# A change to a kernel

A Trainium2 kernel in raw Bass. Each change is traced through the code before it is run; then its result is given, and at the end why.

## The inputs

From the reference program:

~~~python
D_MODEL = 1024
BATCH = 1
SEQ = 512
DEPTH = 1
EPS = 1e-6
CHUNK = 128
SSD_INNER = D_MODEL
SSD_HEADDIM = 64
SSD_HEADS = SSD_INNER // SSD_HEADDIM
SSD_GROUPS = 2
SSD_STATE = 128
SSD_CONV = 4
SSD_CONV_DIM = SSD_INNER + 2 * SSD_GROUPS * SSD_STATE
LRU_WIDTH = D_MODEL
LRU_BLOCKS = 4
LRU_BLOCK = LRU_WIDTH // LRU_BLOCKS
LRU_CONV = 4
LRU_C = 8.0
RET_HEADS = 4
RET_QK_DIM = D_MODEL // (2 * RET_HEADS)
RET_V_DIM = D_MODEL // RET_HEADS
RET_WIDTH = RET_HEADS * RET_V_DIM
ROPE_BASE = 10000.0
FFN_DIM = 3 * D_MODEL
FFN_CONV = 3
N_BRANCHES = 3
IN_SPLITS = (SSD_INNER, SSD_CONV_DIM, SSD_HEADS, LRU_WIDTH, LRU_WIDTH,
             RET_HEADS * RET_QK_DIM, RET_HEADS * RET_QK_DIM, RET_WIDTH, RET_WIDTH,
             N_BRANCHES * D_MODEL)
IN_PROJ_DIM = sum(IN_SPLITS)
DEPTH_2 = 2
N_A_LAYERS = DEPTH_2 // 2
N_B_LAYERS = DEPTH_2 - N_A_LAYERS
D_FF = 2816
FFN_HALF = 0.5
MEM_TOKENS = 256
MEM_HEADS = 4
MEM_HEAD_DIM = 64
MEM_WIDTH = MEM_HEADS * MEM_HEAD_DIM
def setup_inputs(seed=0):
    out = dict(first_inputs(seed))
    for name, value in second_inputs(seed + 1).items():
        if name != "x":
            out[name + "_2"] = value
    return out
def setup_inputs(seed=0):
    import zlib
    import numpy as np
    out = dict(_drawn_inputs(seed))
    spreads = {}
    factors = {'ssd_conv_b': 2.708,
     'ssd_norm': 3.94,
     'lru_b_a': 8.0,
     'lru_b_i': 8.0,
     'norm_ffn': 2.726,
     'ffn_conv_b': 3.8,
     'mem_norm_g_2': 8.0,
     'g_mem_q_2': 8.0,
     'g_mem_k_2': 8.0,
     'g_q_lora_2': 8.0,
     'g_q_nope_2': 8.0,
     'g_q_rope_2': 8.0,
     'kv_norm_g_2': 8.0,
     'g_ckv_2': 8.0,
     'g_k_nope_2': 8.0,
     'g_k_rope_2': 8.0}
    for name, (base, spread) in spreads.items():
        noise = np.random.default_rng([zlib.crc32(name.encode()), seed]).standard_normal(out[name].shape)
        drawn = base * np.exp(spread * noise) if base else spread * noise
        out[name] = __import__('jax').numpy.asarray(drawn.astype(out[name].dtype))
    for name, factor in factors.items():
        out[name] = (out[name] * factor).astype(out[name].dtype)
    return out
~~~

## The kernel

This version passes the check below. Parts that the changes do not touch are left out, as marked.

~~~python
from contextlib import ExitStack
import numpy as np
import concourse.bass as bass
from concourse import mybir
F32 = mybir.dt.float32
F32R = mybir.dt.float32r
I32 = mybir.dt.int32
ALU = mybir.AluOpType
ACT = mybir.ActivationFunctionType
AX = mybir.AxisListType
P = 128
S = 512
D = 1024
DT = D // P
# ... lines 15 to 27 left out
MEM, MEM_HEADS, MEM_D = 256, 4, 64
# ... lines 29 to 136 left out
def build(nc, A, out):
    with ExitStack() as ctx:
# ... lines 139 to 203 left out
        with ExitStack() as two:
# ... lines 205 to 209 left out
            with ExitStack() as m:
# ... lines 211 to 213 left out
                with ExitStack() as a:
                    cat_hi = sb(a, "cat_hi", [P, DT, S], F32R)
                    cat_lo = sb(a, "cat_lo", [P, DT, S], F32R)
                    mem_x = sb(a, "mem_x", [P, DT, MEM])
# ... lines 218 to 266 left out
        gain_loaded = sem("gain_loaded")
# ... lines 268 to 279 left out
        side_loaded = sem("side_loaded")
        out_stored = sem("out_stored")
# ... lines 282 to 331 left out
        mem_squared = sem("mem_squared")
# ... lines 333 to 346 left out
        mem_sems = attention_sems("mem")
# ... lines 348 to 358 left out
        TURNED, OUTS = (AUX + 2, AUX + 3), (AUX, AUX + 1)
        def score_bank(at_step, side):
            return SCORES[at_step % 2][side]
        def out_tiles(a, k):
            return (a.pair(k),) if a is mem_pairs else (2 * a.pair(k), 2 * a.pair(k) + 1)
        def out_bank(tile):
            return ps[:, OUTS[tile % 2]]
        FIRST_SCORES, FIRST_TURNED, FIRST_OUT = (ps[:, AUX + 1], ps[:, AUX + 2]), ps[:, AUX + 3], ps[:, AUX]
        def by_head(r):
            return ROUNDS[r][0][1].isdigit()
        def round_width(r):
            return P if by_head(r) else 2 * P
        def square_of(r, j):
            return (2, 3, 6)[j] if r == 0 else 3 * (r % 2) + j
        IDENT, ONES = mat["ident"], mat["ones"]
        eps_col = small[:, 160:161]
        whole = [(5, 0), (6, 0), (7, 0), (6, WIDTH[1])]
        def bank(t):
            return ps[:, t % BANKS]
        def lru_bank(b, m):
            return ps[:, AUX + m] if m < 4 else ps[:, (2 * b + m) % BANKS]
        def spread_bank(hd):
            return ps[:, AUX + hd % 2] if hd >= 2 else bank(ST["ssd_y"].t + 2 + hd)
        def vcol(name, c, i=None, step=0):
            return col(vec, VCOL[name] + c, i, step)
        CV = {"lru_x": 0, "xbc": 8, "f1_in": 20}
        GATES = {"f1_in": 12, "s0a_in": 36, "s0b_in": 58, "s1a_in0": 80, "s1a_in": 84, "s1b_in": 102}
        EARLY = {name: 3 for name in ("f1_in", "s0a_in", "s0b_in", "s1a_in0", "s1b_in")}
        def repeat(eng, name, group, body, steps=None, peel=False, cut=None):
            times = ST[name].tiles // group
            tail = int(ST[name].n + ST[name].panels == PANELS)
            edges = [int(peel), *([cut] if cut else []), times - tail]
            if peel:
                body(None, 0)
            for head, end in zip(edges, edges[1:]):
                loops = end - head
                pair = 2 if loops % 2 == 0 else 1
                if loops == pair:
                    for k in range(pair):
                        body(None, head + k)
                    continue
                with eng.Fori(0, loops // pair) as j:
                    i = j * pair if pair > 1 else j
                    if steps:
                        steps[0].enter(i, steps[1], pair)
                    for k in range(pair):
                        body(i, head + k)
                if steps:
                    steps[0].leave(loops)
            if tail:
                body(None, times - 1)
        def lows(n, cols=slice(0, KB * P)):
            return w_lo[:, n % RAW, cols]
        def lo_of(n):
            return lo_by_pool if split_by_pool(n) else lo_ready
        block = ctx.enter_context(nc.Block())
        @block.sync
        def _(sp):
            wst = A["wstream"]
            sp.dma_start(vec[:, 0:DT], A["vec"][:, 0:DT]).then_inc(gain_loaded, 16)
            sp.dma_start(raw[:, 0], wst[0]).then_inc(w_loaded[0], 16)
            for j in range(DT // 2):
                sp.dma_start(x[:, 2 * j:2 * j + 2], A["x"][:, 2 * j:2 * j + 2]).then_inc(x_loaded[j], 16)
            sp.dma_start(raw[:, 1], wst[1]).then_inc(w_loaded[1], 16)
            sp.dma_start(mats[:, 0:2], A["mats"][:, 0:2]).then_inc(ones_loaded, 16)
            sp.dma_start(mats[:, 2:], A["mats"][:, 2:]).then_inc(const_loaded, 16)
            sp.dma_start(vec[:, DT:], A["vec"][:, DT:]).then_inc(const_loaded, 16)
            for n in range(2, RAW):
                sp.dma_start(raw[:, n], wst[n]).then_inc(w_loaded[n], 16)
            def load(n, i=None):
                sp.wait_ge(panel_done, at(n + 1, i, RAW))
                src = wst[n + RAW] if i is None else wst[bass.ds(i * RAW + (n + RAW), 1)].rearrange("a p n -> (a p) n")
                sp.dma_start(raw[:, n % RAW], src).then_inc(w_loaded[n % RAW], 16)
            rounds = (PANELS - RAW) // RAW
            with sp.Fori(0, rounds) as i:
                for n in range(RAW):
                    load(n, i)
            for n in range(rounds * RAW, PANELS - RAW):
                load(n)
            last = ST["s1b_out"]
            for t in range(DT):
                sp.wait_ge(posted, last.s + t + 1)
                sp.dma_start(out[:, t], x[:, t]).then_inc(out_stored, 16)
            sp.wait_ge(out_stored, 16 * DT)
        @block.gpsimd
        def _(pool):
            def split_run(run):
                first, last = POOL_RUNS[run]
                def one(n, i=None):
                    pool.wait_ge(hi_ready, at(n + 1, i, RAW))
                    nc.gpsimd.tensor_tensor(lows(n), raw[:, n % RAW], w_hi[:, n % HL].bitcast(F32), ALU.subtract)\
                        .then_inc(lo_by_pool, 1)
                def beside(n):
                    rows, lows = SMALL_PANELS[n]
                    cols = slice(lows, lows + rows)
                    by_tile = lambda ap: ap.rearrange("p (k c) -> p k c", c=P)[:, :, cols]
                    pool.wait_ge(hi_ready, n + 1)
                    nc.gpsimd.tensor_tensor(by_tile(w_hi[:, n % HL]), by_tile(raw[:, n % RAW]),
                                            by_tile(w_hi[:, n % HL]).bitcast(F32), ALU.subtract).then_inc(lo_by_pool, 1)
                def plain(first, last):
                    whole = (last - first + 1) // RAW
                    if whole > 1:
                        with pool.Fori(0, whole) as i:
                            for n in range(first, first + RAW):
                                one(n, i)
                        first += whole * RAW
                    for n in range(first, last + 1):
                        one(n)
                for n in SMALL_PANELS:
                    if first <= n <= last:
                        plain(first, n - 1)
                        beside(n)
                        first = n + 1
                plain(first, last)
            split_run("first")
            pool.wait_ge(posted, ST["br0"].s + 8)
            pool.dma_start(rope_r[:], A["rope_r"]).then_inc(side_loaded, 16)
            pool.wait_ge(side_loaded, 16)
            pool.dma_start(tmp[:], A["ret_decay"]).then_inc(side_loaded, 16)
            pool.wait_ge(side_loaded, 32)
            for c in range(DT):
                pool.wait_ge(posted, ST["br2"].s + c + 1)
# ... lines 481 to 487 stand in the diff
            pool.dma_start(krope[:, 0].bitcast(I32), A["positions"].to_broadcast([P, S])).then_inc(side_loaded, 16)
            split_run("s1a")
            pool.wait_ge(posted, ST["s1a_out"].s + 8)
            pool.wait_ge(side_loaded, 64)
            pool.dma_start(mem_x1[:], A["mem"]).then_inc(side_loaded, 16)
            pool.wait_ge(side_loaded, 80)
            split_run("mla")
            split_run("uq")
            split_run("wo1")
        @block.tensor
        def _(pe):
            aux = [0]
            norms = [0]
            hs = [0]
            late = [0]
            def three(dst, hi_w, lo_w, hi_x, lo_x, first, last):
                nc.tensor.matmul(dst, hi_w, hi_x, start=first, stop=False)
                nc.tensor.matmul(dst, hi_w, lo_x, start=False, stop=False)
                return nc.tensor.matmul(dst, lo_w, hi_x, start=False, stop=last)
            def blocks(n, k):
                sl = slice(k * P, (k + 1) * P)
                return w_hi[:, n % HL, sl], lows(n, sl)
            def bank_free(t, i=None, step=0):
                if t >= BANKS:
                    pe.wait_ge(drained, at(t - BANKS + 1, i, step))
            def tile_part(n, t, hi, lo, part, parts, ktiles, i=None, nstep=0, tstep=0, ready=None, cols=S, more=None,
                          between=None, order=None):
                if n == 0:
                    pe.wait_ge(head_lo, 1)
                else:
                    pe.wait_ge(lo_of(n), at(split_count(n), i, nstep))
                if part == 0:
                    bank_free(t, i, tstep)
                ks = order or range(part * KB, min(part * KB + KB, ktiles))
                end = order[-1] if order else ktiles - 1
                for k in ks:
                    if between and k == between[0]:
                        between[1]()
                    if n == 0 and P * k == HEAD:
                        pe.wait_ge(lo_of(n), 1)
                    if ready:
                        pe.wait_ge(ready[0], ready[1](k))
                    if more and more[1](k):
                        pe.wait_ge(more[0], more[1](k))
                    mm = three(bank(t)[:, 0:cols], *blocks(n, k - part * KB), hi[:, k], lo[:, k],
                               k == 0, k == end)
                mm.then_inc(panel_done, 1)
            def small_tile(n, t, hi, lo, ready=None):
                pe.wait_ge(lo_of(n), split_count(n))
                bank_free(t)
                for k in range(KB):
                    if ready:
                        pe.wait_ge(ready[0], ready[1](k))
                    both = w_hi[:, n % HL, k * P:(k + 1) * P]
                    nc.tensor.matmul(bank(t), both, hi[:, k], start=k == 0, stop=False)
                    mm = nc.tensor.matmul(bank(t), both, lo[:, k], start=False, stop=k == KB - 1)
                mm.then_inc(panel_done, 1)
            def gemm(name, hi, lo, ready=None, ktiles=KB, groups=None, in_second=None, more=None,
                     between=None, order=None, during=None):
                st, parts = ST[name], -(-ktiles // KB)
                def body(i, o):
                    first = i is not None or o == 0
                    for b in range(4):
                        for part in range(parts):
                            start = first and b == 0
                            if during:
                                during(4 * o + b, part)
                            tile_part(st.n + (4 * o + b) * parts + part, st.t + 4 * o + b, hi, lo, part, parts, ktiles,
                                      i, 4 * parts, 4, ready if start else None, more=more if start else None,
                                      between=between if start else (KB // 2, in_second) if in_second and i is None and o == 0 and b == 1
                                      else None, order=order if start else None)
                if groups is None:
                    repeat(pe, name, 4, body, peel=in_second is not None)
                for o in groups or ():
                    body(None, o)
            def h_tile(k):
                return hs[0] - DT + k + 1
            def norm_sum(ready, value, cols=S, tiles=DT):
                pe.wait_ge(ready, value)
                if aux[0]:
                    pe.wait_ge(aux_used, aux[0])
# ... lines 569 to 1083 left out
        def _(act):
# ... lines 1085 to 1146 left out
            def memory_hi(l, mem, hi, tiles=range(DT)):
                for k in tiles:
                    nc.scalar.activation(hi[:, k], mem[:, k], ACT.Copy, scale=vcol("mem_norm_g_2", 8 * l + k))\
# ... lines 1150 to 1173 left out
            act.wait_ge(gain_loaded, 16)
# ... lines 1175 to 1405 left out
            for n in range(ST["conv0"].n, ST["mem0"].n):
# ... lines 1407 to 1409 left out
                if n == ST["conv0"].n + 2:
                    act.wait_ge(side_loaded, 48)
                    nc.scalar.activation(mem_squares, mem_x[:], ACT.Square).then_inc(mem_squared, 1)
                if n == ST["conv0"].n + 3:
                    memory_hi(0, mem_x, mem_hi)
# ... lines 1415 to 1456 left out
            for g in range(3):
                split(st.n + g + 1)
                if g == 0:
                    latent_root(acc[:], 3 * P)
                    act.wait_ge(side_loaded, 80)
# ... lines 1462 to 1550 left out
        def _(dve):
# ... lines 1552 to 1606 left out
            def square_sum(src, final, cols=S, scratch=None):
                sq = (tmp[:, 3] if scratch is None else scratch)[:, 0:cols]
                done(v.tensor_tensor(sq, src, src, ALU.mult))
                ins = v.tensor_tensor(acc[:, 0:cols], acc[:, 0:cols], sq, ALU.add)
# ... lines 1611 to 1633 left out
            def convolve(dst, src, taps, weight, bias, c, i, step, final, first):
# ... lines 1635 to 1637 left out
                else:
                    done(v.tensor_scalar(dst, src[:, first:first + S], w[0], bias(c, i, step), ALU.mult, ALU.add))
                for k in range(1, taps):
                    ins = v.scalar_tensor_tensor(out=dst, in0=src[:, first + k:first + k + S], scalar=w[k], in1=dst,
                                                 op0=ALU.mult, op1=ALU.add)
# ... lines 1643 to 1646 left out
            def log1p_twice(n, z, w):
                done(v.tensor_scalar(z, n, 2.0, None, ALU.add))
# ... lines 1649 to 1653 left out
                for k in range(7, 0, -1):
                    done(v.scalar_tensor_tensor(out=n, in0=n, scalar=coef[k], in1=w, op0=ALU.add, op1=ALU.mult))
                done(v.scalar_tensor_tensor(out=n, in0=n, scalar=1.0, in1=z, op0=ALU.add, op1=ALU.mult))
# ... lines 1657 to 1703 left out
            def residual(scale, name, gain, base=None, to=(h_hi, h_lo), old=None):
                st = ST[name]
                def post(c, i):
# ... lines 1707 to 1713 left out
                    ins = v.scalar_tensor_tensor(out=xt, in0=src, scalar=scale, in1=xt if base is None else base[:, c],
                                                 op0=ALU.mult, op1=ALU.add)
# ... lines 1716 to 1728 left out
            dve.wait_ge(gain_loaded, 16)
# ... lines 1730 to 1752 left out
            for k in range(1, DT):
                dve.wait_ge(act_squared, k + 1)
                ins = v.tensor_tensor(x_squares[0], x_squares[0], x_squares[k], ALU.add)
# ... lines 1756 to 1762 left out
            def lru_taps(c):
                src, dst = drained_to[c], xb[:, c]
                w = [vcol("lru_conv_w", 8 * k + c) for k in range(4)]
                done(v.tensor_scalar(dst, src, w[3], vcol("lru_conv_b", c), ALU.mult, ALU.add))
                for back in range(1, 4):
                    later = dst[:, back:]
                    ins = v.scalar_tensor_tensor(out=later, in0=src[:, 0:S - back], scalar=w[3 - back], in1=later,
                                                 op0=ALU.mult, op1=ALU.add)
# ... lines 1771 to 1800 left out
            done(v.scalar_tensor_tensor(out=neg, in0=lam, scalar=0.0, in1=neg, op0=ALU.max, op1=ALU.add))
# ... lines 1802 to 1808 left out
            for b in range(LRU_BLOCKS):
                n, t = st.n + 3 * b, st.t + 6 * b
                split(n + 2)
                for m in range(2):
# ... lines 1813 to 1815 left out
                    done(v.scalar_tensor_tensor(out=u, in0=u, scalar=1.0, in1=xb[:, j], op0=ALU.add, op1=ALU.mult))
                    done(v.scalar_tensor_tensor(out=fall[:, j], in0=q, scalar=1.0, in1=tmp[:, m], op0=ALU.add, op1=ALU.mult))
                    done(v.tensor_scalar(fall[:, j], fall[:, j], -1.0, 1.0, ALU.mult, ALU.add))
                split(n + 3)
                for m in range(2):
# ... lines 1821 to 1823 left out
                    done(v.scalar_tensor_tensor(out=root_t, in0=q, scalar=1.0, in1=root_t, op0=ALU.add, op1=ALU.mult))
                    done(v.tensor_tensor(u, u, root_t, ALU.mult))
                    done(v.tensor_tensor_scan(root_t, fall[:, j], u, 0.0, ALU.mult, ALU.add))
# ... lines 1827 to 1839 left out
            done(v.tensor_tensor(raw_dt, raw_dt, neg, ALU.add))
# ... lines 1841 to 1843 left out
            done(v.scalar_tensor_tensor(out=dt_rows[:, 0], in0=raw_dt, scalar=0.0, in1=neg, op0=ALU.max, op1=ALU.add))
            done(v.tensor_scalar(dt_rows[:, 1], dt_rows[:, 0], small[0:16, 9:10], None, ALU.mult))
            for c in range(CH):
                ins = v.tensor_tensor_scan(acs[:, P * c:P * c + P], ONES[0:16, 0:1].to_broadcast([16, P]),
                                           dt_rows[:, 1, P * c:P * c + P], 0.0, ALU.mult, ALU.add)
# ... lines 1849 to 1876 left out
            for j in range(DT):
# ... lines 1878 to 1882 left out
                if j == 0:
                    v.memset(acs2[:].bitcast(F32), 0.0)
                    done(v.tensor_tensor(pick2[:], IDENT[:, 0:16], IDENT[:, 32:48], ALU.add))
# ... lines 1886 to 1894 left out
            def carry(g, c, b):
# ... lines 1896 to 1902 left out
                v.tensor_tensor(states[c][g], states[c][g], ps[:, b], ALU.add).then_inc(state_taken, 1)
            def pair_in(p):
# ... lines 1905 to 1909 left out
                done(v.scalar_tensor_tensor(out=y, in0=y, scalar=vcol("ssd_d", p), in1=stage[:, (st.s + p) % 2],
                                            op0=ALU.mult, op1=ALU.add))
                v.tensor_tensor(y[:, P:S], y[:, P:S], late, ALU.add).then_inc(posted, 1)
# ... lines 1913 to 1937 left out
            def next_branch(name, split_out=False, gate=lambda c, i: pick(sg, c, i, 4)):
                def post(c, i):
                    part, m = tmp[:, 2 + c % 2], pick(x, c, i, 4)
                    done(v.tensor_tensor(part, gate(c, i), stage[:, (ST[name].s + c) % 2], ALU.mult))
                    ins = v.tensor_tensor(m, m, part, ALU.add)
# ... lines 1943 to 1961 left out
            def rope_last(i):
# ... lines 1963 to 1965 left out
                for e in range(2):
                    rows = slice(64 * e, 64 * e + 64)
                    ins = v.tensor_tensor(qk[64:P, dst + e], a[rows], b[rows], ALU.add)
# ... lines 1969 to 1972 left out
            dve.wait_ge(side_loaded, 32)
# ... lines 1974 to 2059 left out
            def unnormed(c, i):
                xt, z, final, gain = pick(x, c, i, 4), tmp[:, 2], vcol("norm_final", c, i, 4), gain2(0, 0)(c, i)
                done(v.tensor_tensor(xt, xt, stage[:, (ST["f1_out"].s + c) % 2], ALU.add))
# ... lines 2063 to 2066 left out
                v.tensor_tensor(spare[:, 0], spare[:, 0], z, ALU.add).then_inc(tile_squared, 1)
# ... lines 2068 to 2070 left out
            def two_roots():
                both = spare[:, 1]
                dve.wait_ge(ss_done, norms[0] + 2)
                done(v.tensor_scalar(both, ps[:, AUX], EPS / D, EPS * EPS, ALU.mult, ALU.add))
                v.scalar_tensor_tensor(out=both, in0=ps[:, AUX + 1], scalar=1.0 / D, in1=both, op0=ALU.mult, op1=ALU.add)\
# ... lines 2076 to 2097 left out
            def memory_sum():
                dve.wait_ge(mem_squared, 1)
                v.tensor_reduce(acc[:, 0:MEM], mem_squares.rearrange("p k n -> p n k"), AX.X, ALU.add).then_inc(acc_ready, 1)
# ... lines 2101 to 2105 left out
            def memory_lo(l, mem, hi, lo, tiles):
                for k in tiles:
                    dve.wait_ge(mem_cast, 8 * l + k + 1)
                    v.scalar_tensor_tensor(out=lo[:, k], in0=mem[:, k], scalar=vcol("mem_norm_g_2", 8 * l + k),
# ... lines 2110 to 2154 left out
            memory_lo(0, mem_x, mem_hi, mem_lo, range(0, 4))
            conv_part(ST["conv1"], 2, 0, 2)
            memory_lo(0, mem_x, mem_hi, mem_lo, range(4, 8))
# ... lines 2158 to 2188 left out
            def rotary_angle():
                dve.wait_ge(side_loaded, 64)
                done(v.tensor_copy(angle, krope[:, 0].bitcast(I32)))
                done(v.tensor_scalar(angle, angle, vcol("inv_freq", 0), None, ALU.mult))
            def rotary_turns(quarter):
                done(v.tensor_scalar(turns, angle, 1.0 / (2 * np.pi), quarter, ALU.mult, ALU.add))
                done(v.tensor_scalar(turns, turns, magic, magic, ALU.add, ALU.subtract))
            def rotary_rest(part, quarter):
                done(v.scalar_tensor_tensor(out=part, in0=turns, scalar=-c1, in1=angle, op0=ALU.mult, op1=ALU.add))
                done(v.scalar_tensor_tensor(out=part, in0=turns, scalar=-c2, in1=part, op0=ALU.mult, op1=ALU.add))
                done(v.scalar_tensor_tensor(out=part, in0=turns, scalar=-c3, in1=part, op0=ALU.mult, op1=ALU.add))
                done(v.tensor_scalar(part, part, quarter * 2 * np.pi, 3.1415925, ALU.add, ALU.min))
# ... lines 2201 to 2225 left out
            done(v.tensor_tensor(krope[top, 0], krope[top, 0], tmp[top, 2], ALU.add))
# ... lines 2227 to 2229 left out
            def turn(tile):
# ... lines 2231 to 2233 left out
                v.tensor_tensor(tile, tile, turned, ALU.add).then_inc(aux_used, 1)
            def latent_key(c, part):
                if (c, part) == (0, 1):
                    v.tensor_tensor(tmp[:, 0], ckv[:, 0], ckv[:, 0], ALU.mult)
                    done(v.tensor_tensor(tmp[:, 1], ckv[:, 1], ckv[:, 1], ALU.mult))
                    v.tensor_tensor(tmp[:, 0], tmp[:, 0], tmp[:, 1], ALU.add).then_inc(sq_ready, 1)
# ... lines 2240 to 2265 left out
            for k in range(1, 3):
                dve.wait_ge(query_squared, k + 1)
                ins = v.tensor_tensor(tmp[:, 0], tmp[:, 0], tmp[:, k], ALU.add)
# ... lines 2269 to 2352 left out
def wide(w, to=P):
# ... lines 2354 to 2423 left out
def kernel(**inputs):
    from concourse import bacc
    from concourse.bass_utils import run_bass_kernel_spmd
    I = {k: np.asarray(a) for k, a in inputs.items()}
# ... lines 2428 to 2431 left out
        I[name] = np.concatenate([I[name].reshape(-1), np.zeros(P - SSD_HEADS, np.float32)])
    for name in ("g_mem_q_2", "g_mem_k_2", "g_q_rope_2", "g_k_rope_2"):
        I[name] = np.repeat(I[name].reshape(-1, 1, 64), 2, 1)
    vecs = np.concatenate([I[name].reshape(n, P) for name, n in VECS]).T
    tiles = lambda a: a.reshape(a.shape[-2], DT, P).transpose(2, 1, 0)
    arrays = {
        "x": tiles(I["x"]), "mem": tiles(I["mem_2"]), "positions": I["positions_2"].reshape(1, S), "vec": vecs, "mats": mats,
# ... lines 2439 to 2442 left out
    A = {k: nc.dram_tensor("in_" + k, a.shape, mybir.dt.from_np(a.dtype), kind="ExternalInput").ap() for k, a in arrays.items()}
    out = nc.dram_tensor("out", (P, DT, S), F32, kind="ExternalOutput").ap()
    build(nc, A, out)
    r = run_bass_kernel_spmd(nc, [{"in_" + k: a for k, a in arrays.items()}], core_ids=[0])
    return r.results[0]["out"].transpose(2, 1, 0).reshape(1, S, D)
~~~

## The check

Each version is built for the chip and then run in the instruction-level simulator with its race detector on. The run must end, and the outputs must be finite and agree with the reference within bounds. A version can fail by a data race, a semaphore race, a deadlock, NaN or inf, wrong values, a read of memory that it has not written, or a refusal by the build. The simulator fills memory that was never written with NaN and refuses most reads of bytes that still belong to an earlier tile.

## Change 1, to the kernel above

~~~diff
--- before.py
+++ after.py
@@ -481,7 +481,9 @@
                 k = c // 2 + RET_HEADS * (c % 2)
                 pool.dma_start(x_in[:, k], A["x"][:, k]).then_inc(x_again[k], 16)
             pool.wait_ge(posted, ST["s0a_out"].s + 8)
-            pool.dma_start(mem_x[:], A["mem"]).then_inc(side_loaded, 16)
+            nc.gpsimd.memset(mem_x[:], 0.0).then_inc(gain_loaded, 1)
+            pool.wait_ge(gain_loaded, 17)
+            pool.dma_start(mem_x[:], A["mem"], accum_op=ALU.add).then_inc(side_loaded, 16)
             pool.wait_ge(side_loaded, 48)
             split_run("conv0")
             split_run("conv")
~~~

### Trace

1. The diff has one hunk, in the gpsimd block after `pool.wait_ge(posted, ST["s0a_out"].s + 8)`. It adds a gpsimd memset of `mem_x` to 0.0 with +1 on `gain_loaded`. It adds `pool.wait_ge(gain_loaded, 17)`. It gives the `mem` load `accum_op=ALU.add`, still +16 on `side_loaded`. Buffer: `mem_x`, [128, 8, 256] F32, 8 KiB per partition. No allocation, bank or shape changes.

2. Are the operands legal? `mem_x` is allocated by `sb` beside `cat_lo`, so it is SBUF, and memset is a GPSIMD operation. The accumulating DMA is issued from `pool`. The Trainium skill's DMA page ties accumulate during DMA to the software path, issued from GpSimd, which this is. A cast is not involved: `mem_x` takes the default dtype and the existing plain load already used the same pair. Each destination element is named once, with 8 * 256 = 2048 elements per partition, so no accumulate meets another within the transfer.

3. Can the accumulate read `mem_x` before the zeros have landed? The increment hangs on the memset itself, and on GPSIMD completion of a writing instruction means that its data has landed for all eight cores. The pool queue then stops at 17 before issuing the DMA. `gain_loaded` receives 16 from `sp.dma_start(vec[:, 0:DT], ...)` and 1 here, a total of 17. The value 17 therefore cannot be reached without the memset, nor without the whole of the first load. The read half of the accumulate follows the zeros.

4. Could the +1 let an earlier `wait_ge(gain_loaded, 16)` pass on 15 engine completions plus one? The printed waiters are ACT and DVE, each at its start. The memset is issued only after `posted` reaches `s0a_out.s + 8`. `posted` is raised by DVE instructions such as those in `next_branch`, which follow `dve.wait_ge(gain_loaded, 16)` in DVE's order. DVE then also waits `act_squared` up to 8 in the loop `for k in range(1, DT)`, so ACT has advanced past its own `act.wait_ge(gain_loaded, 16)` printed before the squares. Both waits were met by the load alone. At the memset the count is already 16, and it moves 16 to 17 once.

5. Does using one semaphore for a DMA and an engine break the rule? The DMA keeps its 16 and the compute instruction its 1. The advice that the semaphore be 0 at first DMA use holds, since the DMA comes first and the +1 follows much later. No later printed DMA uses `gain_loaded`. Uses in left-out lines cannot be seen; the value stays at or above 16 for them.

6. Who else touches the bytes of `mem_x` when the memset starts? The stack `a` may lie over earlier tensors. The former first writer was the DMA, issued right after the same `posted` wait. The memset stands behind that identical wait, so every earlier reader or writer ordered before the old DMA by it is also ordered before the memset. The memset covers exactly `mem_x[:]`, the region which the DMA wrote, so its footprint is not wider. Pool's own neighbours before it are the `x_in` loads; their `x_again` semaphores are not awaited by pool. The consumer lines are left out, but the old write to `mem_x` depended on the same ordering, and the new one adds no earlier access.

7. Readers: ACT waits `side_loaded` 48 before `mem_squares` from `mem_x`, and `memory_hi(0, mem_x, mem_hi)` follows on ACT. DVE's `memory_lo` waits `mem_cast`, raised behind it. Counts on `side_loaded` run 16 (`rope_r`), 32 (`ret_decay`), 48 (`mem`), 64 (`positions`), 80 (`mem_x1`). The accumulating DMA contributes the same 16, so thresholds 32, 48, 64 and 80 keep their meaning.

8. Values: 0.0 + mem equals mem in fp32, apart from the sign of a zero, which no later square or product turns into an error. The memset leaves no byte unwritten, so no NaN enters the sum. Does another write land between read and write of the accumulate? Pool is held at `side_loaded` 48 right after, and the `mem_x1` load comes far later.

9. Deadlock: the wait for 17 depends on sp's first DMA and on pool's preceding memset, neither of which waits on pool. The cycle cannot form.

10. Forecast: the riskiest new access is the accumulate's read of `mem_x`, closed by `pool.wait_ge(gain_loaded, 17)`. The residual risk is a builder or detector objection to the shared semaphore; the printed order supports a pass.

Verdict before the run: it passes the check (chance of passing: 84 in 100).

### Result

The version passed the check.

## Why change 1 passed

A near version failed with a data race:

~~~text
RaceCondition: Single-core race (core 0)
READ(mem_x) without proper synchronization with prior op WRITE(mem_x) that updates out_stored to 16, but this READ only waited on out_stored >= 0. The prior op is SDMA packets on SWDGE queue 0 (qPoolDynamic) engines 0,1,2,3,4,5,6,7,8,9,10,11,12,13,14,15 (#11 on engine 0).
Prior Instruction I-210 :  PL DMACopy wait:S[side_loaded]>=48 out=[dt.float32@mem_x_set:[[2048, 128], [1, 2048]]] in=[dt.float32@in_mem_set:[[2048, 128], [1, 2048]]] queue=qPoolDynamic mode=Copy oob_is_err=True cce_op=AluOpType.add single_packet=False ant_dge_precooked=False  update:S[out_stored]+=16
[cut]
~~~

From that version to this one:

~~~diff
--- before.py
+++ after.py
@@ -440,5 +440,5 @@
                 sp.wait_ge(posted, last.s + t + 1)
                 sp.dma_start(out[:, t], x[:, t]).then_inc(out_stored, 16)
-            sp.wait_ge(out_stored, 16 * DT+16)
+            sp.wait_ge(out_stored, 16 * DT)
         @block.gpsimd
         def _(pool):
@@ -482,8 +482,8 @@
                 pool.dma_start(x_in[:, k], A["x"][:, k]).then_inc(x_again[k], 16)
             pool.wait_ge(posted, ST["s0a_out"].s + 8)
-            pool.dma_start(mem_x[:], A["mem"]).then_inc(side_loaded, 16)
+            nc.gpsimd.memset(mem_x[:], 0.0).then_inc(gain_loaded, 1)
+            pool.wait_ge(gain_loaded, 17)
+            pool.dma_start(mem_x[:], A["mem"], accum_op=ALU.add).then_inc(side_loaded, 16)
             pool.wait_ge(side_loaded, 48)
-            pool.dma_start(mem_x[:], A["mem"], accum_op=ALU.add).then_inc(out_stored, 16)
-            pool.wait_ge(out_stored, 16)
             split_run("conv0")
             split_run("conv")
~~~

The most fragile place is the accumulating DMA on `mem_x`, which reads the buffer and writes it later. Two orders are needed. Before it, `pool.wait_ge(gain_loaded, 17)` needs 16 from the first `vec` load plus 1 from the memset, so the zeros have landed. After it, the DMA itself carries `.then_inc(side_loaded, 16)`, the third 16 on that semaphore. `act.wait_ge(side_loaded, 48)` before `nc.scalar.activation(mem_squares, mem_x[:], ACT.Square)` therefore covers the accumulate.

In the near version the plain load raised `side_loaded` to 48, and the accumulate I-210 raised `out_stored` instead. In the printed lines only Pool, with `pool.wait_ge(out_stored, 16)`, and SP, with its last wait for `16 * DT+16`, waited on that semaphore; neither wait holds back a reader on ACT. The message shows a READ of `mem_x` that had waited only on `out_stored >= 0`. The reader is cut off; it is likely the `ACT.Square` read, released by 48.

The rule is the DMA page's: data has landed once the DMA's full semaphore increment has arrived, and an accumulate writes its destination late. A reader must be ordered behind the completion of the last write, for example by a wait on its semaphore or on an increment raised behind such a wait.

The trace in hindsight. The forecast was right. Steps 3 and 7 decided it: 16 + 1 = 17 orders the zeros before the accumulate, and 16, 32, 48, 64, 80 on `side_loaded` keep the readers behind it. Both counts hold on recount. Step 4 rests partly on left-out lines, since the increment of `act_squared` is not printed; step 7 does so for the increment of `mem_cast`. Step 6 leans on the ordering of the old load for earlier users of the bytes, which the printed lines do not show. The pass settles, for the simulator, the doubt in step 10 about sharing `gain_loaded`, and the reuse of bytes in step 6. A chip was not run.

To carry over. When a load becomes an accumulating DMA, check that its initialiser is ordered before issue by a wait or an explicit drain, and that the consumers' semaphore is raised by the accumulate itself or behind a wait on it, not merely by an earlier write of the same buffer.
